# A change to a kernel

A Trainium2 kernel in raw Bass. Each change is traced through the code before it is run; then its result is given, and at the end why.

## The inputs

From the reference program:

~~~python
D_MODEL = 2048
BATCH = 1
SEQ = 512
DEPTH = 2
N_EVEN = (DEPTH + 1) // 2
N_ODD = DEPTH // 2
RWKV_WIDTH = D_MODEL // 2
RWKV_HEAD = 64
RWKV_HEADS = RWKV_WIDTH // RWKV_HEAD
RWKV_LORA = 64
S5_WIDTH = D_MODEL // 2
S5_GROUP = 16
S5_GROUPS = S5_WIDTH // S5_GROUP
S5_STATE = 64
A_IN = 4 * RWKV_WIDTH + 2 * RWKV_LORA
B_IN = 2 * S5_WIDTH
EVEN_IN = A_IN + B_IN
EVEN_MIX = RWKV_WIDTH + S5_WIDTH
MLA_HEADS = 16
QK_NOPE = 128
QK_ROPE = 64
V_HEAD = 128
Q_LORA = 512
KV_LORA = 512
MLA_WIDTH = MLA_HEADS * V_HEAD
ODD_IN = Q_LORA + KV_LORA + QK_ROPE + MLA_WIDTH
ROPE_BASE = 10000.0
Q_BLOCK = 128
NORM_EPS = 1e-6
LNX_EPS = 64e-5
kernel_name = 'hybrid_rwkv7_s5_mla_trunk'
~~~

The reference program's inputs, by name, type and shape:

~~~text
x: float32 [1, 512, 2048]
c: float32 [1, 2048]
positions: int32 [1, 512]
ev_ada_w: float32 [1, 2048, 6144]
ev_ada_b: float32 [1, 6144]
ev_norm_pre: float32 [1, 2048]
ev_norm_post: float32 [1, 2048]
ev_w_in: float32 [1, 2048, 6272]
ev_mu: float32 [1, 4224]
ev_w0: float32 [1, 1024]
ev_w2: float32 [1, 64, 1024]
ev_a0: float32 [1, 1024]
ev_a2: float32 [1, 64, 1024]
ev_k_k: float32 [1, 1024]
ev_k_a: float32 [1, 1024]
ev_r_k: float32 [1, 1024]
ev_lnx_g: float32 [1, 1024]
ev_lnx_b: float32 [1, 1024]
ev_lam_re: float32 [1, 64, 64]
ev_lam_im: float32 [1, 64, 64]
ev_log_dt: float32 [1, 64]
ev_b_re: float32 [1, 64, 64, 16]
ev_b_im: float32 [1, 64, 64, 16]
ev_c_re: float32 [1, 64, 16, 64]
ev_c_im: float32 [1, 64, 16, 64]
ev_d: float32 [1, 1024]
ev_glu_w: float32 [1, 1024, 1024]
ev_glu_b: float32 [1, 1024]
ev_w_out: float32 [1, 2048, 2048]
od_ada_w: float32 [1, 2048, 6144]
od_ada_b: float32 [1, 6144]
od_norm_pre: float32 [1, 2048]
od_norm_post: float32 [1, 2048]
od_w_in: float32 [1, 2048, 3136]
od_q_norm: float32 [1, 512]
od_w_q_up: float32 [1, 512, 3072]
od_kv_norm: float32 [1, 512]
od_w_kv_up: float32 [1, 512, 4096]
od_w_out: float32 [1, 2048, 2048]
~~~

## The kernel

This version passes the check below. Parts that the changes do not touch are left out, as marked.

~~~python
import concourse.bass as bass
from concourse import mybir
from contextlib import ExitStack
import numpy as np
F32 = mybir.dt.float32
F32R = mybir.dt.float32r
ALU = mybir.AluOpType
ACT = mybir.ActivationFunctionType
AX = mybir.AxisListType
P = 128
D = 2048
L = 512
KT = D // P
TT = L // P
# ... lines 15 to 18 left out
NC = L // CH
# ... lines 20 to 41 left out
P_UP = P_IN1 + 1 + 12 * 2
# ... lines 43 to 53 left out
        self.eng, self.sem, self.base, self.n = eng, sem, 0, 0
# ... lines 55 to 61 left out
    def enter(self, i, per, first=0):
# ... lines 63 to 67 left out
class Banks:
    def __init__(self, banks):
        self.banks, self.jobs = banks, []
    def add(self, key, reader):
        self.jobs.append((key, reader))
# ... lines 73 to 76 left out
    def copies(self, key):
        who = self.engine(key)
# ... lines 79 to 81 left out
    def bank(self, key):
# ... lines 83 to 86 left out
def rwkv_jobs():
    jobs = Banks(range(6))
# ... lines 89 to 101 left out
    for n in range(LEVELS):
        for u in range(2):
            for c in range(0, NC, 4):
                jobs.add(("at", n, u, c), "dve")
        for u in range(2 if n else 0):
            for c in range(0, NC, 4):
                if n < LEVELS - 1:
                    jobs.add(("inv", n, u, c), "dve")
                jobs.add(("invT", n, u, c), "dve")
    for c in range(NC):
        for x, who in (("w", "act"), ("u", "act"), ("s", "dve")):
            for u in range(2):
                jobs.add((x, c, u), who)
    for x in ("mean", "var"):
        for u in range(2):
            jobs.add((x, u), "dve" if x == "mean" else "act")
    return jobs
# ... lines 119 to 122 left out
def s5_count(turn, key, among=tuple(S5_JOBS)):
# ... lines 124 to 131 left out
def s5_turns(engine, turn):
# ... lines 133 to 135 left out
    with engine.Fori(1, FT // 2 - 1) as k:
# ... lines 137 to 140 left out
def attention_jobs():
    jobs = Banks(range(6))
    for a in range(2):
# ... lines 144 to 155 stand in the diff
    ctx = ExitStack()
    with ctx:
        slab_bytes = (nc.sbuf_usable_end - nc.sbuf_base - 1024) // 32 * 32
# ... lines 159 to 169 left out
        def sem(name):
            return ctx.enter_context(nc.semaphore(name))
# ... lines 172 to 183 left out
        ident = sb("ident", [P, P])
        ones = sb("ones", [P, P])
# ... lines 186 to 188 left out
        sum_parts = sb("sum_parts", [P, TT, 8])
        gp = [sb("gp0", [P, D]), None]
        keep = top[0]
        xt = sb("xt", [P, TT, D])
# ... lines 193 to 197 left out
        res = [sb(f"res{s}", [P, 2, L]) for s in range(2)]
# ... lines 199 to 238 left out
        b_d, k_d, v_d = two("b_d", [P, NC, P]), two("k_d", [P, NC, P]), two("v_d", [P, NC, P])
# ... lines 240 to 288 left out
        key_pe = sb("key_pe", [P, L])
# ... lines 290 to 299 left out
        probs = [sb(f"probs{a}", [P, TT, L]) for a in range(2)]
        qn, qp, key9 = ([sb(f"{n}{a}", [P, L]) for a in range(2)] for n in ("qn", "qp", "key"))
        v9 = sb("v9", [P, TT, 2 * P])
# ... lines 303 to 305 left out
        neg_tri = sb("neg_tri", [P, P])
# ... lines 307 to 309 left out
        ps = [ctx.enter_context(nc.psum_tensor(f"ps{i}", [P, 512], F32)) for i in range(8)]
        def col(name, i, n=1):
            o = COLS[name][0]
            return cols[:, o + i:o + i + n]
        def rcol(name, i, j=0, step=1, rows=slice(0, P)):
# ... lines 315 to 317 left out
        hi_ready, lo_ready, piece_used = sem("hi_ready"), sem("lo_ready"), sem("piece_used")
        phase_over = sem("phase_over")
# ... lines 320 to 326 left out
        acc_ready, mod_sums, mod_ready = sem("acc_ready"), sem("mod_sums"), sem("mod_ready")
        x_normed, x_turned, z_scaled = sem("x_normed"), sem("x_turned"), sem("z_scaled")
        z_ready, root_done = sem("z_ready"), sem("root_done")
        proj_out = sem("proj_out")
        mixed = sem("mixed")
        res_stored = [sem(f"res_stored{s}") for s in range(2)]
        u_stored = [sem(f"u_stored{s}") for s in range(2)]
# ... lines 334 to 339 stand in the diff
            "norm_root", "bonus_ready", "bonus_in", "operands", "v_blocks", "state_zero"))
        y_out, y_centred, y_squared = sem("y_out"), sem("y_centred"), sem("y_squared")
        y_ready, y_copied, y_normed, y_summed = (sem(n) for n in (
# ... lines 343 to 360 left out
        a_job, a_act, a_dve = sem("a_job"), sem("a_act"), sem("a_dve")
# ... lines 362 to 372 left out
        def split_hi(act, k, n):
            s = n % 2
            act.wait_ge(raw_full[s], k * 16 + (n // 2 + 1) * 16)
            if not (isinstance(k, int) and k == 0 and n < 2):
                act.wait_ge(piece_used, k * 2 + (n - 1))
            act.activation(whi[s][:, :], raw[s][:, :], ACT.Copy).then_inc(hi_ready, 1)
# ... lines 379 to 386 left out
        def over(eng, n):
            eng.drain().then_inc(phase_over, 1)
            eng.wait_ge(phase_over, 3 * n)
# ... lines 390 to 398 left out
        def _(sp):
            sp.dma_start(cols[:, :], A["cols"]).then_inc(cols_in, 16)
            sp.dma_start(ident[:, :], A["ident"]).then_inc(ident_in, 16)
# ... lines 402 to 415 left out
            sp.wait_ge(phase_over, 3)
# ... lines 417 to 431 left out
            sp.wait_ge(mod_ready, 2)
# ... lines 433 to 435 left out
            sp.wait_ge(phase_over, 6)
# ... lines 437 to 458 left out
            with sp.Fori(0, FT // 2 - 1) as k:
                sp.wait_ge(r_job, k * len(rj.jobs) + rj.number(("rate", 1)))
# ... lines 461 to 474 left out
            sp.wait_ge(phase_over, 3 * 3)
# ... lines 476 to 495 left out
            sp.wait_ge(phase_over, 3 * 4)
# ... lines 497 to 512 left out
            def store_h(to, layer):
                for t in range(TT):
                    sp.wait_ge(h_ready, TT * layer + t + 1)
# ... lines 516 to 519 left out
            with sp.Fori(0, 8) as k:
# ... lines 521 to 523 left out
            sp.wait_ge(phase_over, 3 * 5)
# ... lines 525 to 527 left out
            sp.dma_start(neg_tri[:, :], A["neg_tri"]).then_inc(rope_in, 16)
            load_piece(sp, 0, P_IN1 + 2)
            with sp.Fori(0, 12) as k:
                load_piece(sp, k, P_IN1 + 3)
                load_piece(sp, k, P_IN1 + 4)
            with sp.Fori(0, 8) as k:
                load_piece(sp, k, P_UP + 2)
                load_piece(sp, k, P_UP + 3)
            for first, end in ((0, 2), (2, 7)):
                with sp.Fori(first, end) as k:
                    load_piece(sp, k, P_OUT1 + 2)
                    load_piece(sp, k, P_OUT1 + 3)
                if first == 0:
# ... lines 541 to 543 left out
            sp.wait_ge(h_stored, 32 * TT)
        @block.gpsimd
        def _(pool):
            pool.memset(ones[:, :], 1.0).then_inc(consts_set, 1)
            with pool.Fori(0, P_GLU // 2) as k:
# ... lines 549 to 554 stand in the diff
                    pool.wait_ge(bonus_ready, k * 2 + (u + 1))
                    pool.wait_ge(y_normed, k * 2 + (u + 3))
                    pool.tensor_tensor(y_t[u], y_t[u], bonus[u][:, :], ALU.add).then_inc(y_summed, 1)
# ... lines 558 to 560 left out
            pool.wait_ge(phase_over, 3 * 3)
# ... lines 562 to 564 left out
            with pool.Fori(P_GLU // 2 + 1, N_PIECES // 2) as k:
# ... lines 566 to 568 left out
        def _(act):
            ch = Chain(act, act_chain)
            act.wait_ge(cols_in, 16)
            act.activation(csilu[:, :], col("c", 0, 16), ACT.Silu).then_inc(csilu_set, 1)
            def norm_stage(layer, xt, ztmp, squares):
                if layer == 0:
                    act.wait_ge(x_in, 16)
                for t in range(TT):
                    if layer == 1:
                        act.wait_ge(h_ready, t + 1)
                    ch(act.activation(squares[t], xt[:, t, :], ACT.Square, accum_out=small[:, t:t + 1]))
                ch.wait()
                act.activation(small[:, 4:8], small[:, 0:4], ACT.Sqrt, bias=EPS,
# ... lines 582 to 588 stand in the diff
                        act.wait_ge(z_ready, KT * layer + k - 1)
                    act.activation(ztmp[:, k % 2, :], ps[2 + k % 2][:, :], ACT.Identity,
                                   bias=modc[layer][:, k:k + 1],
# ... lines 592 to 594 left out
            split_hi(act, 0, 1)
            act.wait_ge(piece_used, 1)
            act.activation(shift[:, 0, 1:257], ps[7][:, 0:256], ACT.Copy).then_inc(proj_out, 1)
            act.activation(shift[:, 0, 257:], ps[7][:, 256:], ACT.Copy).then_inc(proj_out, 1)
            split_hi(act, 0, 2)
            act.wait_ge(mixed, 1)
            act.activation(lo_in[0:64, :], lo_in[0:64, :], ACT.Tanh)
            def copy_group(k, u):
                split_hi(act, k * 2, 2 * u + 3)
                split_hi(act, k * 2, 2 * u + 4)
                act.wait_ge(piece_used, k * 4 + (2 * u + 3))
                act.wait_ge(mixed, k * 2 + (u + 1))
                ch(act.activation(shift[:, 0, 1:], ps[2 * u][:, :], ACT.Copy))
                act.activation(shift[:, 1, 1:], ps[2 * u + 1][:, :], ACT.Copy).then_inc(proj_out, 1)
            def store_group(k, u, silu):
                act.wait_ge(mixed, k * 2 + (u + 2))
                if silu:
                    ch(act.activation(res[u][:, :, :], res[u][:, :, :], ACT.Silu))
                    ch.wait()
                act.dma_start(mixed_d[k * 2 + u].rearrange("j p t -> p j t"),
                              res[u][:, :, :]).then_inc(res_stored[u], 16)
            with act.Fori(0, 6) as k:
# ... lines 617 to 621 left out
            with act.Fori(6, 8) as k:
# ... lines 623 to 627 left out
            def u_group(k, u, first):
                split_hi(act, k * 2, 2 * u + 3)
                split_hi(act, k * 2, 2 * u + 4)
                act.wait_ge(piece_used, k * 4 + (2 * u + 3))
                if not first:
                    act.wait_ge(u_stored[u], (k - 8) * 16)
                for t in range(TT):
                    o = act.activation(ures[u][:, t, :], ps[4 - 4 * u + t][:, 0:256], ACT.Copy)
                    if t < TT - 1:
                        ch(o)
                o.then_inc(proj_out, 1)
                ch.wait()
                act.wait_ge(proj_out, k * 2 + (u + 3))
# ... lines 641 to 645 left out
            for k in range(10, 12):
                for u in range(2):
                    if k * 4 + 2 * u + 4 < P_GLU:
                        split_hi(act, k * 2, 2 * u + 3)
# ... lines 650 to 663 stand in the diff
                def job(key):
                    act.wait_ge(r_job, k * len(rj.jobs) + rj.number(key))
                    return ps[rj.bank(key)]
# ... lines 667 to 670 left out
                for u in range(2):
                    b = job(("decay", u))
                    act.activation(cum[u][:, :], b[:, :], ACT.Sigmoid,
                                   bias=rcol("w0", k, u, 2)).then_inc(r_act, 1)
                    b = job(("rate", u))
                    act.activation(rate[u][:, :], b[:, :], ACT.Sigmoid,
                                   bias=rcol("a0", k, u, 2)).then_inc(r_act, 1)
                for u in range(2):
                    for h in range(2):
                        act.activation(
                            v_d[u][64 * h:64 * h + 64, :, 64 * h:64 * h + 64],
                            rkv[u][64 * h:64 * h + 64, 2, :].rearrange("p (c t) -> p c t", c=NC),
                            ACT.Copy).then_inc(v_blocks, 1)
# ... lines 684 to 693 left out
                for u in range(2):
                    for x, to in (("b", b_t), ("k", k_t), ("v", v_t)):
                        for c in range(0, NC, 4):
                            b = job(("turn", x, u, c))
                            act.activation(to[u][:, c:c + 4, :].rearrange("p c s -> p (c s)"),
                                           b[:, :], ACT.Copy).then_inc(r_act, 1)
# ... lines 700 to 703 left out
                for c in range(NC):
                    for n, x in enumerate("wu"):
                        for u in range(2):
                            b = job((x, c, u))
                            act.activation(wu[u][:, n, :], b[:, 0:P], ACT.Copy).then_inc(r_act, 1)
# ... lines 709 to 732 left out
            def group_u(k, n):
                act.wait_ge(ucm_in, k * 32 + (16 * n + 16))
                act.activation(ugm[:, :, :].rearrange("c g (j p) -> c j g p", j=T8),
                               ucm[:, :, :].rearrange("c j (g p) -> c j g p", g=GB),
                               ACT.Copy).then_inc(u_grouped, 1)
# ... lines 738 to 742 left out
            def front5(turn, n):
                p = job5(turn, "uc")
                act.activation(uc[n][:, :, :].rearrange("p g c -> p (g c)"), p[:, :],
                               ACT.Copy).then_inc(s_act, 1)
                for m in range(2):
                    p = job5(turn, f"wv{m}")
                    act.activation(wv[n][:, 4 * m:4 * m + 4, :].rearrange("p g c -> p (g c)"), p[:, :],
                                   ACT.Copy).then_inc(s_act, 1)
            def turn5_act(turn, b, f, g):
                p = job5(turn, "v")
                act.activation(vin[:, :, :].rearrange("p g c -> p (g c)"), p[:, :], ACT.Copy).then_inc(s_act, 1)
                if f:
                    front5(turn, f[1])
                for m in range(2):
                    p = job5(turn, f"y{m}")
                    act.activation(
                        ycm[:, :, 64 * m:64 * m + 64].rearrange("c j (g p) -> c j g p", p=GP),
                        p[0:C8, :].rearrange("c (g j p) -> c j g p", g=4, p=GP), ACT.Copy).then_inc(s_act, 1)
# ... lines 761 to 789 left out
            for n in range(4):
# ... lines 791 to 795 left out
                act.activation(gsig[u][:, 1, :], ps[2 * u + 1][:, :], ACT.Sigmoid,
                               bias=col("glub", 2 * n + 1)).then_inc(glu_out, 1)
            def out_group(layer, k, u, last=False):
                first = (P_OUT0, P_OUT1)[layer] + 2 * u + 2
# ... lines 800 to 805 left out
                for t in range(TT):
# ... lines 807 to 809 left out
                    ch(o) if t < TT - 1 else o.then_inc(out_read, 1)
            def out_stage(layer):
# ... lines 812 to 814 left out
                act.sem_inc(out_read, 2)
# ... lines 816 to 831 left out
            split_hi(act, 0, P_IN1 + 2)
            act.sem_inc(in1_read, 2)
# ... lines 834 to 837 left out
            def in1_group(k, u, to, func):
                for h in range(2):
                    split_hi(act, k * 2, P_IN1 + 3 + 2 * u + h)
                act.wait_ge(piece_used, k * 4 + (P_IN1 + 3 + 2 * u))
                ch(act.activation(to[0], ps[2 * u][:, :], func))
                act.activation(to[1], ps[2 * u + 1][:, :], func).then_inc(in1_read, 1)
            with act.Fori(0, 2) as k:
                ch.enter(k, 2)
                for u in range(2):
                    in1_group(k, u, [cq[:, :, :].rearrange("p (a b) t -> p a b t", b=4)[:, k, 2 * u + j]
                                     for j in range(2)], ACT.Copy)
                ch.leave(2)
            for first, end in ((0, 2), (2, 4)):
                with act.Fori(first, end) as k:
                    ch.enter(k, 2, first)
                    for u in range(2):
                        in1_group(k + 2, u, [sg1[:, :, :].rearrange("p (a b) t -> p a b t", b=4)
                                             [:, k, 2 * u + j] for j in range(2)], ACT.Silu)
                    ch.leave(2)
                if first == 0:
# ... lines 858 to 862 left out
            for i in range(8):
                act.activation(zh[:, i, :], cq[:, i, :], ACT.Copy).then_inc(c_hi, 1)
            act.wait_ge(c_split, 8)
            act.sem_inc(a_act, aj.total("act"))
            with act.Fori(0, H // 2) as k:
                def job(key):
                    act.wait_ge(a_job, k * len(aj.jobs) + aj.number(key))
                    return ps[aj.bank(key)]
                for a in range(2):
# ... lines 872 to 883 stand in the diff
                        act.wait_ge(max_ready, k * 8 + (i + 1))
                        p = job(("s", a, b))
# ... lines 886 to 891 stand in the diff
        @block.tensor
# ... lines 893 to 902 stand in the diff
                for j in range(4):
                    last = pe.matmul(ps[4 + j][:, :], ones[:, :], acc[:, 2, 512 * j:512 * (j + 1)],
                                     start=True, stop=True)
                return last
            def normed_input(layer, xt, diag, piece):
# ... lines 908 to 917 left out
                for k in range(KT):
                    if k >= 2:
                        pe.wait_ge(z_scaled, KT * layer + k - 1)
                    for t in range(TT):
# ... lines 922 to 927 left out
                product(KT - 1).then_inc(piece_used, 1)
            def half_tile(bank, s, h, j, width, wide):
                for kk in range(wide):
# ... lines 931 to 933 left out
                    for n, (a, b) in enumerate(((hi, zh), (hi, zl), (lo, zh))):
                        last = pe.matmul(bank, a, b[:, k, :], start=(k == 0 and n == 0),
                                         stop=(k == KT - 1 and n == 2))
                return last
            def group(k, n, b):
                for h in range(2):
                    piece_ready(pe, k, n + h)
                    for j in range(2):
                        last = half_tile(ps[b + j][:, :], (n + h) % 2, h, j, 256, 8)
# ... lines 943 to 949 stand in the diff
                with pe.Fori(first, end) as k:
                    for u in range(2):
                        pe.wait_ge(proj_out, k * 2 + (u + 1))
                        group(k * 2, 2 * u + 1, 2 * u)
                if first == 0:
                    pe.wait_ge(acc_ready, 2)
                    gate_sums().then_inc(mod_sums, 1)
            pe.wait_ge(mod_ready, 2)
            with pe.Fori(8, 10) as k:
                for u in range(2):
                    pe.wait_ge(proj_out, k * 2 + (u + 1))
                    for h in range(2):
                        piece_ready(pe, k * 2, 2 * u + 1 + h)
                        s = (1 + h) % 2
                        for t in range(TT):
                            for kk in range(8):
                                kt = h * 8 + kk
                                hi, lo = (w[s][:, kk * 256:(kk + 1) * 256] for w in (whi, wlo))
                                for n, (a, b) in enumerate(((zh, hi), (zl, hi), (zh, lo))):
                                    last = pe.matmul(ps[4 - 4 * u + t][:, 0:256],
                                                     a[:, kt, t * P:(t + 1) * P], b,
# ... lines 971 to 984 stand in the diff
                    for who, count in (("dve", r_dve), ("act", r_act)):
                        counts = [1 + rj.copies(x) for x in keys if rj.engine(x) == who]
                        if counts:
                            pe.wait_ge(count, k * rj.total(who) + max(counts))
                def bank(key, *needs):
                    old = rj.before(key)
                    has_read(*needs, *([] if old is None else [old]))
                    return ps[rj.bank(key)]
# ... lines 993 to 996 left out
                for u in range(2):
                    pe.wait_ge(pair_in[u], k * 32 + 32)
                    for n, x in enumerate(("decay", "rate")):
                        b = bank((x, u))
                        mm(b[:, :], lora[u][:, n, :], lo_in[:, :], True, True).then_inc(r_job, 1)
                for u in range(2):
                    b = bank(("norm", u))
# ... lines 1004 to 1006 left out
                for u in range(2):
                    b = bank(("bonus", u))
                    pe.wait_ge(bonus_in, k * 2 + (u + 1))
                    mm(b[:, :], blk1[:, :], bonus[u][:, :], True, True).then_inc(r_job, 1)
                    for x, src in (("b", b_d), ("k", k_d)):
                        for c in range(0, NC, 2):
                            b = bank(("pairs", x, u, c))
# ... lines 1014 to 1018 left out
                    for x, src in (("b", b_d), ("k", k_d), ("v", v_d)):
                        for c in range(0, NC, 4):
                            b = bank(("turn", x, u, c))
                            if x == "v":
                                pe.wait_ge(v_blocks, k * 4 + (2 * u + 2))
                            for i in range(4):
                                last = pe.transpose(b[:, i * P:(i + 1) * P],
                                                    src[u][:, c + i, :], ident[:, :])
                            last.then_inc(r_job, 1)
                for n in range(LEVELS):
                    for u in range(2):
                        for c in range(0, NC, 4):
                            b = bank(("at", n, u, c), ("pairs", "b", u, c + 2) if n == 0 else
                                     ("at", 0, u, c) if n == 1 else ("inv", n - 1, u, c))
                            for i in range(4):
                                if n == 0:
                                    last = pe.transpose(b[:, i * P:(i + 1) * P],
                                                        rb[u][:, c + i, CH:], ident[:, :])
# ... lines 1037 to 1040 left out
                    for u in range(2 if n else 0):
                        for c in range(0, NC, 4):
                            for x in ("inv", "invT") if n < LEVELS - 1 else ("invT",):
                                b = bank((x, n, u, c), ("at", n, u, c),
# ... lines 1045 to 1051 left out
                for c in range(NC):
                    old, new = c % 2, (c + 1) % 2
                    for u in range(2):
                        b = bank(("w", c, u), *([] if c else [("turn", "v", u, 4),
                                                              ("pairs", "k", u, 6)]))
                        mm(b[:, 0:P], rk[u][:, c, CH:], v_t[u][:, c, :], True, False)
# ... lines 1058 to 1064 stand in the diff
                        b = bank(("u", c, u), ("w", c, u),
                                 *([] if c else [("invT", LEVELS - 1, u, 4)]))
                        mm(b[:, 0:P], inv_t[u][:, c, :], wu[u][:, 0, :], True, True).then_inc(r_job, 1)
                    for u in range(2):
                        b = bank(("s", c, u))
                        mm(b[:, 0:P], ident[:, :], state[u][:, old, :], True, False)
# ... lines 1071 to 1081 left out
                for u in range(2):
                    b = bank(("mean", u))
                    pe.wait_ge(y_copied, k * 2 + (u + 1))
                    mm(b[:, :], blk1[:, :], y_t[u], True, True).then_inc(r_job, 1)
                for u in range(2):
                    b = bank(("var", u))
# ... lines 1088 to 1093 left out
            def turn_tables(turn, k, n):
                p = ps[S5_JOBS["uc"]]
                pe.wait_ge(u_grouped, k * 2 + (n + 1))
                for g in range(GB):
                    last = pe.matmul(p[:, g * C8:(g + 1) * C8], ugm[:, g, :], ident[0:C8, 0:C8],
# ... lines 1099 to 1156 left out
            for n in range(4):
# ... lines 1158 to 1171 left out
                last.then_inc(piece_used, 1)
# ... lines 1173 to 1181 left out
            def time_major(bank, s, h, at):
# ... lines 1183 to 1189 left out
                last.then_inc(piece_used, 1)
# ... lines 1191 to 1193 left out
            for first, end in ((0, 4), (4, 6)):
# ... lines 1195 to 1198 left out
                if first == 0:
# ... lines 1200 to 1204 left out
                    pe.matmul(ps[5][:, :], ones[:, :], r2[:, :], start=True, stop=True)\
                      .then_inc(c_summed, 1)
            over(pe, 6)
            with pe.Fori(0, H // 2) as k:
                def read9(*keys):
                    for who, count in (("dve", a_dve), ("act", a_act)):
                        turn = aj.total(who)
                        counts = [turn + aj.copies(x) for x in keys if aj.engine(x) == who]
                        if counts:
                            pe.wait_ge(count, k * turn + max(counts))
                def bank9(key, *needs):
                    old, counts = aj.before(key), {"dve": [], "act": []}
                    for x in (*needs, *([old] if old else [])):
                        counts[aj.engine(x)].append(aj.total(aj.engine(x)) + aj.copies(x))
                    if old is None:
                        x = aj.jobs[aj.number(key) - 1 - len(aj.banks)][0]
                        counts[aj.engine(x)].append(aj.copies(x))
                    for who, count in (("dve", a_dve), ("act", a_act)):
                        if counts[who]:
                            pe.wait_ge(count, k * aj.total(who) + max(counts[who]))
                    return ps[aj.bank(key)]
                def up(p, s, first, cs, left=False):
                    for kt in range(4):
                        o = kt * 512 + first
                        hi, lo = whi[s][:, o:o + P], wlo[s][:, o:o + P]
                        for n, (a, b) in enumerate(((hi, zh), (hi, zl), (lo, zh))):
                            last = pe.matmul(p[:, :], a, b[:, cs + kt, :], start=(kt == 0 and n == 0),
                                             stop=(kt == 3 and n == 2))
                            if left and kt == 0 and n == 0:
                                last.then_inc(piece_used, 1)
                    return last
                piece_ready(pe, k, P_UP)
                for a in range(2):
                    for n, x in enumerate(("qn", "qp", "key")):
                        p = bank9((x, a))
                        pe.wait_ge(c_split, 8 if x == "key" else 4)
                        if x == "key":
                            if a == 0:
                                piece_ready(pe, k, P_UP + 1)
                            last = up(p, (P_UP + 1) % 2, a * P, 4, left=(a == 1))
# ... lines 1245 to 1250 stand in the diff
                        for kt in range(4):
                            o = kt * 512 + 256
                            s = (P_UP + 1) % 2
                            hi, lo = (w[s][:, o:o + 256] for w in (whi, wlo))
                            for m, (x, y) in enumerate(((zh, hi), (zl, hi), (zh, lo))):
                                tok = (2 * n + t) * P
# ... lines 1257 to 1277 stand in the diff
                    last.then_inc(a_job, 1)
                def weigh(i):
                    a, b = divmod(i, TT)
                    if b == 0:
                        pe.wait_ge(o_read, k * 2 + (a + 1))
                    read9(("pt", a, b))
                    for n in range(b + 1):
                        last = pe.matmul(ps[6 + a][:, b * P:(b + 1) * P], v9[:, n, a * P:(a + 1) * P],
                                         pt9[i % 2][:, n * P:(n + 1) * P], start=(n == 0), stop=(n == b))
                    if b == TT - 1:
                        last.then_inc(o_ready, 1)
# ... lines 1289 to 1297 left out
        def _(dve):
# ... lines 1299 to 1315 left out
            def add_ada2(k, u, adas):
                for q in range(adas):
# ... lines 1318 to 1322 left out
                        add_ada(2, ada2[m % 2], csilu[:, m:m + 1], ada2_used)
                    else:
                        dve.wait_ge(ada2_full[(3 * u + q) % 2], k * 48 + 16 * (3 + (3 * u + q) // 2))
# ... lines 1326 to 1334 stand in the diff
                ch.wait()
            def finish_gate(layer):
                dve.wait_ge(gb_in, 16 * (2 + layer))
# ... lines 1338 to 1345 left out
            def norm_x(layer, diag):
# ... lines 1347 to 1349 left out
                for t in range(TT):
                    ch(dve.tensor_scalar(diag[:, t, :], ident[:, :], small[:, 8 + t:9 + t], None,
                                         ALU.mult))
                ch.wait()
                dve.sem_inc(x_normed, 1)
# ... lines 1355 to 1363 left out
            norm_x(0, diag1)
            with dve.Fori(1, 2 * KT // A_SLOTS) as k:
                add_ada1(k)
# ... lines 1367 to 1373 stand in the diff
            ch(dve.memset(shift[:, :, 0:1], 0.0))
            ch(dve.memset(acc[:, :, :], 0.0))
            ch.wait()
# ... lines 1377 to 1381 left out
            dve.wait_ge(proj_out, 2)
            mix(0, lo_in[:, :], col("mu", 32)).then_inc(mixed, 1)
            def mix_group(k, u, first):
                dve.wait_ge(proj_out, k * 2 + (u + 3))
                if not first:
                    dve.wait_ge(res_stored[u], k * 16)
                ch(mix(0, res[u][:, 0, :], rcol("mu", k, 2 * u, 4)))
                mix(1, res[u][:, 1, :], rcol("mu", k, 2 * u + 1, 4)).then_inc(mixed, 1)
            for k in range(2):
                for u in range(2):
                    add_ada2(k, u, 4)
                    if k == 1 and u == 1:
                        dve.wait_ge(ada2_used, KT)
                        dve.sem_inc(acc_ready, 1)
                    mix_group(k, u, k == 0)
            dve.wait_ge(mod_sums, 2)
            finish_gate(0)
            dve.sem_inc(mod_ready, 1)
            ch(dve.memset(acc[:, :, :], 0.0))
            ch.wait()
            with dve.Fori(2, 8) as k:
# ... lines 1403 to 1407 left out
            with dve.Fori(8, 10) as k:
                for u in range(2):
                    add_ada2(k, u, 3)
# ... lines 1411 to 1427 stand in the diff
                    dve.wait_ge(r_job, k * len(rj.jobs) + rj.number(key))
                    return ps[rj.bank(key)]
                chunks = lambda ap: ap.rearrange("p (c t) -> p c t", c=NC)
                for u in range(2):
                    dve.memset(state[u][:, 0, :], 0.0).then_inc(state_zero, 1)
                dve.wait_ge(y_normed, k * 2 + 2)
                for u in range(2):
# ... lines 1435 to 1437 left out
                    dve.sem_inc(norm_max, 1)
                    dve.sem_inc(r_dve, 1)
# ... lines 1440 to 1443 left out
                for u in range(2):
# ... lines 1445 to 1461 left out
                    dve.sem_inc(bonus_in, 1)
# ... lines 1463 to 1475 left out
                    dve.sem_inc(operands, 1)
# ... lines 1477 to 1489 left out
                for u in range(2):
                    for c in range(0, NC, 4):
# ... lines 1492 to 1501 left out
                        dve.sem_inc(r_dve, 1)
# ... lines 1503 to 1525 left out
                for u in range(2):
# ... lines 1527 to 1530 left out
                    dve.sem_inc(r_dve, 1)
                    dve.sem_inc(y_centred, 1)
# ... lines 1533 to 1539 left out
            dve.sem_inc(r_dve, 1)
            dve.sem_inc(y_normed, 2)
# ... lines 1542 to 1580 left out
            dve.sem_inc(s5_angle, 1)
# ... lines 1582 to 1615 left out
            def tables(turn, k, n):
# ... lines 1617 to 1621 left out
                dve.sem_inc(s5_angle, 1)
# ... lines 1623 to 1644 left out
            def response(turn, k, n):
# ... lines 1646 to 1655 left out
                dve.sem_inc(kpad_ready, 1)
# ... lines 1657 to 1662 left out
            def state5(turn, k, n):
                flat = lambda ap: ap.rearrange("p g c -> p (g c)")
# ... lines 1665 to 1672 left out
                dve.sem_inc(x_ready, 1)
# ... lines 1674 to 1680 left out
                dve.sem_inc(x_ready, 1)
# ... lines 1682 to 1718 left out
            dve.wait_ge(piece_used, P_GLU + 4)
            split_tiles(FT, FT, lambda i: mix_tiles[:, FT + i, :], mix_split)
            def take_group(layer, k, u):
                dve.wait_ge(piece_used, k * 4 + ((P_OUT0, P_OUT1)[layer] + 2 * u + 2))
# ... lines 1723 to 1727 left out
                dve.sem_inc(out_scaled, 1)
            def finish_layer(layer):
# ... lines 1730 to 1738 left out
                dve.sem_inc(squares_summed, 1)
# ... lines 1740 to 1749 left out
            dve.wait_ge(h_stored, 16 * TT)
# ... lines 1751 to 1755 left out
            dve.sem_inc(angle, 1)
# ... lines 1757 to 1760 left out
            dve.wait_ge(piece_used, P_IN1 + 1)
# ... lines 1762 to 1768 left out
            dve.sem_inc(c_squared, 1)
# ... lines 1770 to 1776 left out
                do(dve.scalar_tensor_tensor(c, c, col(("qn", "kvn")[i // 4], i % 4), r,
                                            ALU.mult, ALU.mult))
# ... lines 1779 to 1784 left out
            dve.sem_inc(a_dve, aj.total("dve"))
            dve.sem_inc(o_read, 2)
            def attention_turn(k, split):
                def job(key):
                    dve.wait_ge(a_job, k * len(aj.jobs) + aj.number(key))
                    return ps[aj.bank(key)]
                for a in range(2):
                    p = job(("qp", a))
                    dve.tensor_tensor(qp[a][:, :], p[:, :], rot[:, :], ALU.mult).then_inc(a_dve, 1)
                for i in range(10):
                    if i < 8:
# ... lines 1796 to 1800 left out
                        dve.sem_inc(max_ready, 1)
                    if i >= 2:
                        n = i - 2
                        a, b = divmod(n, TT)
                        dve.wait_ge(a_act, k * aj.total("act") + (aj.total("act") + aj.copies(("s", a, b))))
# ... lines 1806 to 1935 left out
~~~

## The check

Each version is built for the chip and then run in the instruction-level simulator with its race detector on. The run must end, and the outputs must be finite and agree with the reference within bounds. A version can fail by a data race, a semaphore race, a deadlock, NaN or inf, wrong values, a read of memory that it has not written, or a refusal by the build. The simulator fills memory that was never written with NaN and refuses most reads of bytes that still belong to an earlier tile. The race detector takes semaphore waits and drains, with what follows from them, as order. Queue order serves between TensorE's matmuls and transposes, except in the row-tile case below; on another engine it does not order a compute instruction's write after an earlier compute instruction's read, whatever the distance. It also counts as data races, when nothing orders them, two engines on one PSUM bank and 32-partition quadrant, reads included; two matmuls from different row tiles of one tiling mode into one bank and quadrant; and two Pool instructions in which different Q7 cores both read or both write the same 16 partitions, the cores being counted from each operand's start partition. A wait on an engine's compute instruction covers its earlier compute instructions. Most reads of SBUF or PSUM bytes last written under another tensor's name are refused, padding included.

## Change 1, to the kernel above

~~~diff
--- before.py
+++ after.py
@@ -144,12 +144,14 @@
         jobs.add(("qn", a), "act")
         jobs.add(("qp", a), "dve")
         jobs.add(("key", a), "act")
+    for a in range(2):
+        for b in range(TT):
+            jobs.add(("s", a, b), "act")
     for n in range(2):
         jobs.add(("v", n), "act")
-    for x, who in (("s", "act"), ("pt", "dve")):
-        for a in range(2):
-            for b in range(TT):
-                jobs.add((x, a, b), who)
+    for a in range(2):
+        for b in range(TT):
+            jobs.add(("pt", a, b), "dve")
     assert len(jobs.jobs) % 6 == 0
     return jobs
 def trunk(nc, A, out):
@@ -334,6 +336,7 @@
         mask_in = sem("mask_in")
         pair_in, sg_in = ([sem(f"{n}{u}") for u in range(2)] for n in ("pair_in", "sg_in"))
         r_job, r_dve, r_act = sem("r_job"), sem("r_dve"), sem("r_act")
+        blocks_zero = sem("blocks_zero")
         key_squared, cum_done, exp_done, norm_max = (sem(n) for n in (
             "key_squared", "cum_done", "exp_done", "norm_max"))
         norm_root, bonus_ready, bonus_in, operands, v_blocks, state_zero = (sem(n) for n in (
@@ -549,6 +552,10 @@
                 split_lo(pool, k, 0)
                 split_lo(pool, k, 1)
             split_lo(pool, P_GLU // 2, 0)
+            pool.wait_ge(phase_over, 6)
+            for b in (v_d, b_d, k_d):
+                for u in range(2):
+                    pool.memset(b[u][:, :, :], 0.0).then_inc(blocks_zero, 1)
             pool.sem_inc(y_ready, 2)
             with pool.Fori(0, FT // 2) as k:
                 for u in range(2):
@@ -582,7 +589,7 @@
                                scale=1.0 / D).then_inc(root_done, 1)
                 if layer == 0:
                     split_hi(act, 0, 0)
-                act.wait_ge(mod_ready, 2 * layer + 1)
+                act.wait_ge(mod_ready, 3 * layer + 1)
                 for k in range(KT):
                     act.wait_ge(x_turned, KT * layer + k + 1)
                     if k >= 2:
@@ -650,14 +657,14 @@
                         split_hi(act, k * 2, 2 * u + 4)
                     act.wait_ge(piece_used, k * 4 + (2 * u + 3))
                     act.wait_ge(res_stored[u], 16 * (k - 2))
-                    ch(act.activation(res[u][:, 0, :], ps[4 + 2 * u][:, :], ACT.Silu))
-                    act.activation(res[u][:, 1, :], ps[5 + 2 * u][:, :], ACT.Silu).then_inc(proj_out, 1)
+                    ch(act.activation(res[u][:, 0, :], ps[2 * u][:, :], ACT.Silu))
+                    act.activation(res[u][:, 1, :], ps[2 * u + 1][:, :], ACT.Silu).then_inc(proj_out, 1)
                     ch.wait()
                     act.wait_ge(proj_out, k * 2 + (u + 3))
                     act.dma_start(sgate_d[(k - 10) * 2 + u].rearrange("j p t -> p j t"),
                                   res[u][:, :, :]).then_inc(res_stored[u], 16)
             over(act, 2)
-            act.wait_ge(state_zero, 6)
+            act.wait_ge(blocks_zero, 6)
             act.sem_inc(r_act, 1)
             with act.Fori(0, FT // 2) as k:
                 ch.enter(k, 2)
@@ -872,12 +879,6 @@
                     for x, to in (("qn", qn), ("key", key9)):
                         p = job((x, a))
                         act.activation(to[a][:, :], p[:, :], ACT.Copy).then_inc(a_act, 1)
-                for n in range(2):
-                    p = job(("v", n))
-                    act.activation(v9[:, 2 * n:2 * n + 2, :].rearrange("p t v -> p (t v)"), p[:, :],
-                                   ACT.Copy).then_inc(a_act, 1)
-                split_hi(act, k, P_UP + 2)
-                split_hi(act, k, P_UP + 3)
                 for a in range(2):
                     for b in range(TT):
                         i, w = TT * a + b, (b + 1) * P
@@ -886,6 +887,12 @@
                         act.activation(probs[a][:, b, 0:w], p[:, 0:w], ACT.Exp, scale=SCALE,
                                        bias=stat[:, 0, i:i + 1],
                                        accum_out=stat[:, 1, i:i + 1]).then_inc(a_act, 1)
+                for n in range(2):
+                    p = job(("v", n))
+                    act.activation(v9[:, 2 * n:2 * n + 2, :].rearrange("p t v -> p (t v)"), p[:, :],
+                                   ACT.Copy).then_inc(a_act, 1)
+                split_hi(act, k, P_UP + 2)
+                split_hi(act, k, P_UP + 3)
             over(act, 7)
             out_stage(1)
             over(act, 8)
@@ -893,10 +900,10 @@
         def _(pe):
             pe.wait_ge(ident_in, 16)
             pe.wait_ge(consts_set, 1)
-            def column_sums():
+            def column_sums(bank):
                 flat = acc[:, :, :].rearrange("p a b -> p (a b)")
                 for j in range(32):
-                    last = pe.matmul(ps[0][:, j:j + 1], flat[:, j * P:(j + 1) * P], ones[:, 0:1],
+                    last = pe.matmul(bank[:, j:j + 1], flat[:, j * P:(j + 1) * P], ones[:, 0:1],
                                      start=True, stop=True)
                 return last
             def gate_sums():
@@ -943,7 +950,7 @@
                     last.then_inc(piece_used, 1)
                 return last
             pe.wait_ge(acc_ready, 1)
-            column_sums().then_inc(mod_sums, 1)
+            column_sums(ps[0]).then_inc(mod_sums, 1)
             normed_input(0, xt, diag1, 0)
             over(pe, 1)
             for first, end in ((0, 2), (2, 8)):
@@ -971,14 +978,17 @@
                                                      start=(kt == 0 and n == 0),
                                                      stop=(kt == KT - 1 and n == 2))
                         last.then_inc(piece_used, 1)
-            with pe.Fori(10, 12) as k:
-                for u in range(2):
-                    pe.wait_ge(proj_out, k * 2 + (u + 1))
-                    group(k * 2, 2 * u + 1, 4 + 2 * u)
+            pe.wait_ge(acc_ready, 3)
+            pe.wait_ge(proj_out, 21)
+            gate_sums().then_inc(mod_sums, 1)
+            for k in range(10, 12):
+                for u in range(2):
+                    pe.wait_ge(proj_out, max(22, k * 2 + u + 1))
+                    group(k * 2, 2 * u + 1, 2 * u)
+                if k == 10:
+                    pe.wait_ge(mod_ready, 3)
+                    column_sums(ps[4]).then_inc(mod_sums, 1)
             pe.wait_ge(proj_out, 2 + 24)
-            pe.wait_ge(acc_ready, 3)
-            column_sums()
-            gate_sums().then_inc(mod_sums, 1)
             over(pe, 2)
             with pe.Fori(0, FT // 2) as k:
                 def has_read(*keys):
@@ -1058,7 +1068,7 @@
                         if c:
                             has_read(("s", c - 1, u))
                         else:
-                            pe.wait_ge(state_zero, k * 2 + 8)
+                            pe.wait_ge(state_zero, k * 2 + 2)
                         mm(b[:, 0:P], ra[u][:, c, CH:], state[u][:, old, :], False, True)\
                             .then_inc(r_job, 1)
                     for u in range(2):
@@ -1245,6 +1255,15 @@
                         else:
                             last = up(p, P_UP % 2, a * 256 + n * P, 0)
                         last.then_inc(a_job, 1)
+                for a in range(2):
+                    for b in range(TT):
+                        w, q = (b + 1) * P, slice(b * P, (b + 1) * P)
+                        p = bank9(("s", a, b), ("qn", a), ("qp", a), ("key", a))
+                        pe.matmul(p[:, 0:w], qn[a][:, q], key9[a][:, 0:w], start=True, stop=False)
+                        pe.matmul(p[:, q], ident[:, :], neg_tri[:, :], start=False, stop=False,
+                                  skip_group_check=True)
+                        pe.matmul(p[:, 0:w], qp[a][:, q], key_pe[:, 0:w], start=False, stop=True)\
+                          .then_inc(a_job, 1)
                 for n in range(2):
                     p = bank9(("v", n))
                     for t in range(2):
@@ -1257,21 +1276,12 @@
                                 last = pe.matmul(p[:, t * 256:(t + 1) * 256], x[:, 4 + kt, tok:tok + P],
                                                  y, start=(kt == 0 and m == 0), stop=(kt == 3 and m == 2))
                     last.then_inc(a_job, 1)
-                for a in range(2):
-                    for b in range(TT):
-                        w, q = (b + 1) * P, slice(b * P, (b + 1) * P)
-                        p = bank9(("s", a, b), ("qn", a), ("qp", a), ("key", a))
-                        first = pe.matmul(p[:, 0:w], qn[a][:, q], key9[a][:, 0:w], start=True, stop=False)
-                        if a == 0 and b == 0:
-                            first.then_inc(piece_used, 1)
-                        pe.matmul(p[:, q], ident[:, :], neg_tri[:, :], start=False, stop=False,
-                                  skip_group_check=True)
-                        pe.matmul(p[:, 0:w], qp[a][:, q], key_pe[:, 0:w], start=False, stop=True)\
-                          .then_inc(a_job, 1)
                 def turn_probs(i):
                     a, b = divmod(i, TT)
                     p = bank9(("pt", a, b))
                     pe.wait_ge(probs_ready, k * 8 + (i + 1))
+                    if i == 0:
+                        pe.sem_inc(piece_used, 1)
                     for n in range(b + 1):
                         last = pe.transpose(p[:, n * P:(n + 1) * P], probs[a][:, b, n * P:(n + 1) * P],
                                             ident[:, :])
@@ -1326,9 +1336,9 @@
                         dve.wait_ge(ada2_used, k * 6 + (2 + 3 * u + q))
                         add_ada(q, ada2[(3 * u + q) % 2], csilu[:, :].rearrange(
                             "p (a b) -> p a b", b=2)[:, k - 2, u:u + 1], ada2_used)
-            def finish_columns(layer):
+            def finish_columns(layer, bank):
                 m = modc[layer]
-                ch(dve.tensor_tensor(m[:, :], ps[0][:, 0:32], col(f"ab{layer}", 0, 32), ALU.add))
+                ch(dve.tensor_tensor(m[:, :], bank[:, 0:32], col(f"ab{layer}", 0, 32), ALU.add))
                 ch.wait()
                 ch(dve.scalar_tensor_tensor(m[:, 16:32], m[:, 16:32], 1.0, col(f"pre{layer}", 0, 16),
                                             ALU.add, ALU.mult))
@@ -1367,7 +1377,7 @@
             dve.wait_ge(ada1_used, 2 * KT)
             dve.sem_inc(acc_ready, 1)
             dve.wait_ge(mod_sums, 1)
-            finish_columns(0)
+            finish_columns(0, ps[0])
             dve.sem_inc(mod_ready, 1)
             split_z(0, ztmp)
             over(dve, 1)
@@ -1411,17 +1421,17 @@
             dve.wait_ge(ada2_used, 4 * KT)
             dve.sem_inc(acc_ready, 1)
             dve.wait_ge(mod_sums, 3)
-            finish_columns(1)
             finish_gate(1)
+            dve.sem_inc(mod_ready, 1)
+            dve.wait_ge(mod_sums, 4)
+            finish_columns(1, ps[4])
             dve.sem_inc(mod_ready, 1)
             over(dve, 2)
             for u in range(2):
-                for b in (b_d, k_d, v_d):
-                    dve.memset(b[u][:, :, :], 0.0).then_inc(state_zero, 1)
                 ch(dve.memset(ra[u][:, :, :], 0.0))
                 ch(dve.memset(grow[u][:, :, 0:1], 1.0))
             ch.wait()
-            dve.wait_ge(state_zero, 6)
+            dve.wait_ge(blocks_zero, 6)
             dve.wait_ge(mask_in, 64)
             def rwkv_turn(k):
                 def read(key):
~~~

### Trace

1. The diff in order.
   - `attention_jobs`: `s` precedes `v`, with `pt` last.
   - New semaphore `blocks_zero`; six memsets of `v_d`, `b_d`, `k_d` go from DVE to Pool.
   - `norm_stage` waits `mod_ready` at `3 * layer + 1`.
   - The gate projections (k = 10, 11) use `ps[0..3]` instead of `ps[4..7]`.
   - ACT waits for `blocks_zero`, and its attention turn does exp before the `v` copies and splits.
   - `column_sums` takes a bank. The layer 1 gate sums precede k = 10, and the column sums follow k = 10 in `ps[4]`.
   - The `state_zero` threshold falls from `k * 2 + 8` to `k * 2 + 2`.
   - PE emits `s` before `v`; the `piece_used` increment moves into `turn_probs(0)`.
   - DVE finishes gate 1, signals, then finishes the columns.

2. Does the new job table agree with the emission order? `qn, qp, key` for a = 0, 1 take indices 0..5 and banks 0..5. `s` takes indices 6..13 and banks 0..5, 0, 1. `v` takes 14, 15 in banks 2, 3. `pt` takes 16..23 in banks 4, 5, 0..5. The total is 24, so the mod 6 assertion holds. PE emits qn/qp/key, `s`, `v`, `pt`. ACT now takes its jobs in the same order, and the DVE jobs keep theirs (`qp`, then `pt`). Numbers and copy counts match.

3. Can PE and ACT block each other? s(1,2), index 12, reuses bank 0 from s(0,0); s(1,3) reuses bank 1 from s(0,1). Those need exp 0 and 1, which need `max_ready` 1 and 2. v(0) needs s(0,2), and v(1) needs s(0,3). pt(0,0), index 16, needs s(1,0), index 10, hence `max_ready` 5. No ACT instruction before those exps waits on `v`, `pt` or a later piece. That part has no cycle.

4. Can DVE close a cycle? Its printed loop signals `max_ready` for i < 8, and from i = 2 waits for exp i - 2. Formerly pt(0,0) waited for s(0,2); now it waits for s(1,0), which needs the maximum of i = 4. If DVE waited for pt(0,0) inside iteration 2 or 3, it would stop there for ever. The placement of the `pt` copies is in the left-out lines from 1806. The `probs` buffers hold all eight tiles, so printed storage does not force a copy that early. The question stays open as a risk.

5. Is the new `pe.sem_inc(piece_used, 1)` too early? It is not attached to a v matmul. The Trainium skill's PSUM page warns that a sequencer increment can fire while matmuls are in flight. Its preceding waits, a_act through s(1,0) and `probs_ready`, say nothing of `v`. The consumer is `split_hi(act, k, P_UP + 3)`, which overwrites the slot of P_UP + 1. Before it in ACT's stream stands `job(("v", 1))`, a wait on `a_job`, which the last v matmul increments on completion. So every v read precedes the `whi` write. Pool's low split body is left out; a residual of `whi` would follow `hi_ready`, behind that write. The protection comes from `a_job`.

6. Are the `piece_used` counts intact? The first matmul of key a = 1 gives P_UP + 1 at k = 0, after all qn and qp products. `turn_probs(0)` gives P_UP + 2. Split P_UP + 2 needs P_UP + 1, and split P_UP + 3 needs P_UP + 2. Each turn still adds two. The sem_inc follows the key increment through the wait for s(1,0), and the next turn's increment is later in PE's stream. No double meeting appears.

7. Are attention buffers reused safely? Turn k's s matmuls come after turn k - 1's transposes and weighs. An `a_job` wait on `s` or `v` covers those earlier PE instructions before ACT writes `probs` or `v9`. At k = 7 the relation is the same.

8. PSUM around the gate groups. `u_group(9,0)` brings `proj_out` to 21 after reading `ps[4..7]`. PE waits 21 and `acc_ready` 3, then `gate_sums` writes `ps[4..7]`. `u_group(9,1)` gives 22 after `ps[0..3]`. Group (10,0) waits 22 and writes banks 0, 1; (10,1) waits 22 and writes 2, 3; (11,0) waits 23; (11,1) waits 24. ACT reads the same pairs. DVE reads banks 4..7 meanwhile, which are different banks. `column_sums(ps[4])` waits `mod_ready` 3, after `finish_gate(1)`. RWKV reuse of bank 4 follows DVE's phase 2 drain.

9. Counts of the modulation signals. `mod_sums`: columns 0 gives 1, gate 0 gives 2, gate 1 gives 3, columns 1 gives 4; DVE waits for exactly these. `mod_ready` runs 1, 2, 3, 4, and layer 1 waits 4. Does the `acc_ready` 3 wait stall PE for good? `ada2_used` reaches 16 after k = 0, 1 and gains 6 per k through 9: 16 + 48 = 64 = 4 * KT. No visible dependency on the k = 10 products exists.

10. `finish_gate(1)` now runs beside groups 10 and 11. Could `gp[1]` lie over a live buffer? Its allocation is left out, so no overlap can be shown. `acc` gets no printed write between the gate sums and the column sums.

11. Pool clearing. Pool waits `phase_over` 6, which is three engines through phase 2, before the memsets. ACT and DVE both wait `blocks_zero` 6 before their turns. PE reads the blocks after `operands` or `v_blocks`, signals from engines behind that wait. Pool memsets of SBUF tiles are legal, and each core writes its own partitions.

12. State initialisation. With the six extra increments gone, `state_zero` rises 2 per turn: 2 at k = 0, 4 at k = 1, 16 at k = 7. The threshold `k * 2 + 2` gives these, and `state[u][:, 0, :]` is cleared for both `u` by then.

13. The forecast is a pass. The riskiest new access is ACT's overwrite of piece P_UP + 1's slot, closed by the `a_job` wait for v(1). The main doubt is a deadlock through an early DVE wait for pt(0,0), which would come in the first attention turn; behind it stands a race over where `gp[1]` lies. Neither follows from the printed lines.

Verdict before the run: it passes the check (chance of passing: 64 in 100).

### Result

The version failed with a data race.

~~~text
RaceCondition: Single-core race (core 0)
READ(v9_224) without proper synchronization with prior op WRITE(v9_224) which is Activation instruction #676, but this READ is only synchronized with Activation instructions through #675.
Prior Instruction I-2353 : ACT Activation wait:S[a_job]>=R[Activation_tmp_2350] out=[dt.float32@v9_224_set:[[1024, 128], [1, 512]]] in=[dt.float32@ps2_set:[[512, 128], [1, 512]], 0, 1, 0] func=ActivationFunctionType.Copy  update:S[a_act]++1
Current Instruction I-6948 :  PE Matmult wait:S[a_dve]>=R[PE_tmp_6945] out=[dt.float32@ps6_set:[[512, 128], [1, 128]]] in=[dt.float32@pt90_225_set:[[512, 128], [1, 128]], dt.float32@v9_224_set:[[1024, 128], [1, 128]]] start_tensor_calc=True stop_tensor_calc=True tile_size=(128, 128) tile_position=(0, 0) 
~~~

## Trying a fix

PE Matmult I-6948 reads `v9` at offset 0 into `ps6` with start and stop both true: `weigh` at a = 0, b = 0. The unordered write is ACT #676, I-2353, the `v` 0 copy out of `ps2`; PE's order reaches only #675. `weigh` waits `read9(("pt", a, b))`, an `a_dve` count, which reaches ACT only through the exps. Before the change the `v` copies stood ahead of the exps, so any exp covered them. The ACT hunk moving them after the eight exps removed that cover; step 7 checked only buffer reuse. A repair must make PE wait for the copies it reads. `weigh` reads tiles up to b, whose last copy is `v` b // 2. Waiting there keeps the new order; no other printed access reads `v9`.

~~~diff
--- before.py
+++ after.py
@@ -1291,5 +1291,5 @@
                     if b == 0:
                         pe.wait_ge(o_read, k * 2 + (a + 1))
-                    read9(("pt", a, b))
+                    read9(("pt", a, b), ("v", b // 2))
                     for n in range(b + 1):
                         last = pe.matmul(ps[6 + a][:, b * P:(b + 1) * P], v9[:, n, a * P:(a + 1) * P],
~~~

`read9` adds an `a_act` threshold: copy 13 of 14 for `v` 0, copy 14 for `v` 1, so every tile read is covered. The risk is a deadlock: the copies follow exp 7. The #675 bound fits PE already being ordered behind exp 7 at `weigh(0)`, and both `v` products precede `turn_probs` in PE's stream, so the copies can finish. The left-out order of `turn_probs` and `weigh`, and a later hidden fault, remain as smaller doubts. Chance of passing: 88 in 100.

The patched version passed the check.

The run confirms that `weigh` is ordered behind the `v` copies without a deadlock; the patched version was not run on a chip. The patch cures the fault with no surplus order: `("v", b // 2)` asks for copy 13 at b = 0, 1 and copy 14 at b = 2, 3. It gives up no part of the change. The message bounds PE's order at #675, one before the `v` 0 copy; in ACT's printed order that is exp 7. The DVE lines of the `pt` copies, whose `a_dve` count brings PE that far by `weigh(0)`, are left out.

## Why change 1 failed

A reader of a compute instruction's output has to be ordered, directly or through other engines, after that instruction's own completion or after that of a later compute instruction on its queue; the second serves by the check's rule that a wait on an engine's compute instruction covers its earlier compute instructions. Formerly the `v` copies were ACT copies 5 and 6 of the turn and the exps 7 to 14, so DVE's `a_act` wait for an exp covered them and PE inherited that through `a_dve`.

A chip could be harmed: the Trainium skill's architecture overview says engines run in parallel and are ordered only by semaphores, so PE could read old or partial `v9`.

The trace in hindsight. No step visited `weigh`'s first read of `v9`. Step 2 wrote "Numbers and copy counts match" and step 7 checked only that old readers finish before ACT writes again. Both took the copy-to-read direction as given. Following DVE's wait `aj.copies(("s", a, b))` gives exp copies 5 to 12, below the 13 and 14 of `v`. Running `bank9` for pt(0,0) gives s(1,0), copy 9, which also misses them.

Step 13 then named the slot overwrite as the riskiest access, and a deadlock as the main doubt; neither is what the message reports, and the patched version passes with both left as they were. Step 5 rightly marked the bare `pe.sem_inc(piece_used, 1)` as no completion signal, and its `a_job` argument holds for ACT's `whi` write. The counts in steps 3, 6 and 9 recount correctly.

Step 12's "16 at k = 7" names a turn that RWKV does not have: the definition of `FT` is left out, but a width of 1024 in tiles of 128 gives 8, so `Fori(0, FT // 2)` runs k = 0 to 3 and `state_zero` ends at 8; the threshold itself is right.

Step 10 lets `finish_gate(1)` run beside groups 10 and 11. Before group 11, PE waits `mod_ready` 3, which DVE signals after `finish_gate(1)`, so of the two groups' products only group 10's can run beside it.

To carry over. When a change moves a producer's copies later on their engine's queue, recount for every reader which semaphore value it waits for, directly or through another engine. A wait on a later instruction of that queue may have been the only order for those copies.
